# A change to a kernel

A Trainium2 kernel in raw Bass. Each change is traced through the code before it is run; then its result is given, and at the end why.

## The inputs

From the reference program:

~~~python
D_MODEL = 1024
BATCH = 1
SEQ = 256
DEPTH = 2
CHUNK = 64
Q_BLOCK = 128
N_HEADS = 4
HEAD_DIM = 128
BRANCH_W = N_HEADS * HEAD_DIM
RET_DK = HEAD_DIM
RET_DV = HEAD_DIM
GLA_DK = HEAD_DIM // 2
GLA_DV = HEAD_DIM
GLA_LOWRANK = 16
GLA_TAU = 16.0
FOX_D = HEAD_DIM
N_BRANCH = 3
D_FF = 2816
CONV_W = 3
ROPE_BASE = 10000.0
EPS = 1e-6
IN_SPLITS = (
    N_HEADS * RET_DK, N_HEADS * RET_DK, N_HEADS * RET_DV, N_HEADS * RET_DV,
    N_HEADS * GLA_DK, N_HEADS * GLA_DK, N_HEADS * GLA_DV, GLA_LOWRANK, N_HEADS * GLA_DV,
    N_HEADS * FOX_D, N_HEADS * FOX_D, N_HEADS * FOX_D, N_HEADS,
)
IN_W = sum(IN_SPLITS)
F32 = jnp.float32
D_PLE = 256
N_EVEN = (DEPTH + 1) // 2
N_ODD = DEPTH // 2
A_HEADS = 8
A_KV_HEADS = 2
A_GROUP = A_HEADS // A_KV_HEADS
A_HEAD_DIM = 64
A_WIDTH = A_HEADS * A_HEAD_DIM
A_KV_WIDTH = A_KV_HEADS * A_HEAD_DIM
A_WINDOW = 128
A_PREV_CHUNKS = A_WINDOW // CHUNK
B_WIDTH = 512
B_BLOCKS = 8
B_BLOCK = B_WIDTH // B_BLOCKS
B_CONV = 4
RG_C = 8.0
def setup_inputs(seed=0):
    out = dict(first_inputs(seed))
    for name, value in second_inputs(seed + 1).items():
        if name != "x":
            out[name + "_2"] = value
    return out
def setup_inputs(seed=0):
    import zlib
    import numpy as np
    out = dict(_drawn_inputs(seed))
    spreads = {}
    factors = {'norm1_g': 6.695,
     'norm2_g': 7.818,
     'b_gla_a': 8.0,
     'b_fox_f': 8.0,
     'ret_norm_g': 8.0,
     'gla_norm_g': 8.0,
     'q_norm_g': 8.0,
     'k_norm_g': 8.0,
     'b_mg': 8.0,
     'b_conv': 8.0,
     'ple_bg_2': 8.0,
     'a_sinks_2': 8.0,
     'b_conv_b_2': 4.963,
     'b_ba_2': 64.0,
     'b_bx_2': 49.691,
     'c_norm_g_2': 25.766}
    for name, (base, spread) in spreads.items():
        noise = np.random.default_rng([zlib.crc32(name.encode()), seed]).standard_normal(out[name].shape)
        drawn = base * np.exp(spread * noise) if base else spread * noise
        out[name] = jnp.asarray(drawn.astype(out[name].dtype))
    for name, factor in factors.items():
        out[name] = (out[name] * factor).astype(out[name].dtype)
    return out
~~~

## The kernel

This version passes the check below. Parts that the changes do not touch are left out, as marked.

~~~python
import math
from contextlib import ExitStack
import numpy as np
import concourse.bass as bass
from concourse import mybir
P = 128
T = 256
D = 1024
KD = D // P
DEPTH = 2
FF = 2816
KF = FF // P
HEADS = 4
CH = 64
TT = T // P
EPS = 1e-6
LN_EPS = 1e-5
ALPHA = (2.0 * DEPTH) ** 0.25
NEG = -1e30
A_HEADS = 8
C_HEADS = 8
# ... lines 22 to 30 stand in the diff
F32 = mybir.dt.float32
F32R = mybir.dt.float32r
ACT = mybir.ActivationFunctionType
# ... lines 34 to 64 stand in the diff
        out.append((f"wo{l}", KD, range(KD), "k"))
        for m in range(0, KF, 2):
            if m == 0:
                out.append((f"up_first{l}", KD, range(4), "k"))
# ... lines 69 to 75 stand in the diff
            out.append((f"f{f}_first{l}", KD, range(4), "k"))
            for m in range(2, KF, 2):
                out.append((f"f{f}g{l}", KD, range(m, m + 2), "m"))
                out.append((f"f{f}u{l}", KD, range(m, m + 2), "m"))
            out.append((f"f{f}d{l}", KF, range(KD), "k"))
            if f == 1 and l == 0:
                out.append(("aq", KD, range(4), "k"))
                out.append(("ak", KD, range(1), "m"))
                out.append(("av", KD, range(1), "k"))
                out.append(("abx", KD, range(4), "m"))
                out.append(("abg", KD, range(4), "m"))
                out.append(("abo", KD, range(KD), "k"))
            if f == 1 and l == 1:
                out.append(("cq", KD, range(4), "k"))
                out.append(("cab", KD, range(1), "m"))
                for n, m in (("ck", 0), ("cv", 0), ("cq", 4), ("ck", 4), ("cv", 4)):
                    out.append((n, KD, range(m, m + 4), "m"))
                out.append(("cz", KD, range(KD), "m"))
# ... lines 94 to 111 stand in the diff
        sizes += [(f"b_ada{l}", 48), (f"norm1_g{l}", KD), (f"norm2_g{l}", KD), (f"b_gla{l}", 2),
                  (f"b_fox{l}", 1), (f"ret_g{l}", 4), (f"gla_g{l}", 1), (f"q_g{l}", 1),
                  (f"k_g{l}", 1), (f"b_mg{l}", 24), (f"w_conv{l}", 3 * KF), (f"b_conv{l}", KF)]
# ... lines 115 to 118 left out
    out, at = {}, 0
# ... lines 120 to 128 left out
def widths(table):
    return sum(w for _, w in table)
def columns(table):
    out, at = {}, 0
# ... lines 133 to 136 left out
class Signal:
    def __init__(self, sem):
        self.sem, self.value, self.reached, self.counted = sem, 0, {}, False
# ... lines 140 to 145 left out
    def __getitem__(self, key):
        key = key if isinstance(key, tuple) else (key,)
        return self.sem, (self.reached[key] if self.counted else self.reached.get(key, 1))
    def newest(self):
        return self.sem, self.value
    def again(self):
        self.value, self.counted = 0, True
class Counting:
    def wait_ge(self, *a):
        return self
    def then_inc(self, *a):
        return self
# ... lines 158 to 161 left out
    def activation(self, *a, **k):
        return self
    def tensor_tensor(self, *a, **k):
        return self
# ... lines 166 to 171 left out
    def tensor_tensor_reduce(self, *a, **k):
        return self
# ... lines 174 to 185 left out
class Area:
    def __init__(self, work, at=0):
        self.work, self.at = work, at
    def get(self, *shape):
        n = math.prod(shape)
        assert self.at + n <= WORK, (self.at, n)
        a = self.work[:, self.at:self.at + n]
        self.at += n
        if len(shape) == 2:
            a = a.rearrange("p (a b) -> p a b", a=shape[0])
        return a
# ... lines 197 to 207 left out
    for _ in main:
        finished.add(next(filler, None))
def until(filler, finished, name):
    while name not in finished:
        step = next(filler, "end")
        if step == "end":
            break
        finished.add(step)
def drive_c(decays, chains, filler, finished):
    weave(decays, filler, finished)
    while "cv4" not in finished:
        next(chains[0], None)
        finished.add(next(filler, None))
    for _ in chains[1]:
        next(chains[0], None)
    for _ in chains[0]:
        pass
    until(filler, finished, "all")
FILL_ONE = [("small", 0, None), ("rk", 0, None), ("rk", 2, "rk"), ("rv", "tokens", "rv"), ("rg", 0, None),
            ("rg", 2, "rg"), ("gq", 0, "gq"), ("gk", 0, "gk"), ("gv", "tokens", "gv"), ("gg", 0, None),
            ("gg", 2, "gg"), ("fq", 0, None), ("fq", 2, "fq"), ("fk", 0, None), ("fk", 2, "fk"),
            ("fv", "tokens", "fv")]
# ... lines 230 to 232 left out
CONV_C = [("cq", 0), ("cq", 2)] + [(n, m) for n, m, _ in FILL_C if n != "cz"]
ENDS = ("wo0", "down0", "wo1", "down1", "f1d0", "abo", "pg0", "f1d1", "cwo", "pg1")
def ffn_blocks(f, l):
    first = f"f{f}_first{l}"
    return [((first, 0), (first, 2)) if m == 0 else ((f"f{f}g{l}", m), (f"f{f}u{l}", m)) for m in range(0, KF, 2)]
def conv_blocks(l):
# ... lines 239 to 265 stand in the diff
        elif name in ("down0", "f1d0", "f1d1") and k >= KF - ahead_of[name]:
            slots = range(BASE_SLOTS, CUT_SLOTS)
        elif "_first" in name and not name.startswith("f1"):
            slots = [*range(BASE_SLOTS), 6, 7]
        slot = min(slots, key=lambda i: used[i])
# ... lines 271 to 300 stand in the diff
            return ctx.enter_context(nc.sbuf_tensor(name, shape, dt))
        def semaphore(name):
            return ctx.enter_context(nc.semaphore(name))
        W = Signal(semaphore("weights_multiplied"))
        M = Signal(semaphore("products_done"))
        HI = Signal(semaphore("weights_rounded"))
        LO = Signal(semaphore("weights_remaindered"))
        S = Signal(semaphore("scalar_results"))
        V = Signal(semaphore("vector_results"))
        ADA_DONE = Signal(semaphore("modulations_done"))
        raw_ready = [semaphore(f"raw_ready{i}") for i in range(RAW_SLOTS)]
# ... lines 312 to 314 left out
        x_tok = sb("x_tok", [P, TT, D])
        h_hi = sb("h_hi", [P, KD, T], F32R)
# ... lines 317 to 323 stand in the diff
        base = sb("base", [P, widths(BASE)])
        mods = [sb(f"mod{l}", [P, ADA]) for l in range(2)]
        col = sb("col", [P, 64])
        stats = sb("stats", [P, 40])
        with ExitStack() as beneath:
            below = 0
            for i in range(0, len(EXTRA_SLOTS), 2):
                beneath.enter_context(nc.sbuf_tensor(f"beneath{i}", [P, EXTRA_SLOTS[i] - below], F32))
                for j in range(i, i + 2):
                    for c, name in ((cut_hi, "cut_hi"), (cut_lo, "cut_lo")):
                        c.append(beneath.enter_context(nc.sbuf_tensor(f"{name}{BASE_SLOTS + j}", [P, CUT_TILES, P],
                                                                      F32R))[:, :, :])
                below = EXTRA_SLOTS[i + 1] + 2 * CUT_TILES * P
        work = sb("work", [P, WORK])
# ... lines 338 to 342 left out
        def vcol(name, i=0, n=1, rows=P):
            a, _ = vec_at[name]
# ... lines 345 to 348 left out
        def part(pair, first, n):
            return pair[0][:, first:first + n, :], pair[1][:, first:first + n, :]
        def two_of(x, m):
            return x[:, m:m + 2, :]
        c_row = work[:, WORK - D:WORK]
# ... lines 354 to 376 left out
        one.at = columns(TAB1)
        one.wa2 = ar.get(256)
        one_start = ar.at
        one.rq, one.rk, one.rv, one.rg = ar.get(4, T), ar.get(4, T), ar.get(2, 512), ar.get(4, T)
        one.gq, one.gk, one.gv, one.gg = ar.get(2, T), ar.get(2, T), ar.get(2, 512), ar.get(4, T)
        one_end = ar.at
        one.fq, one.fk, one.fv = ar.get(4, T), ar.get(4, T), ar.get(2, 512)
# ... lines 384 to 402 left out
        ab.S, ab.E, ab.small, ab.sc = ar.get(2048), ar.get(2048), ar.get(64), ar.get(8, 384)
# ... lines 404 to 406 left out
        cc.tab, cc.at = ar.get(widths(TABC)), columns(TABC)
# ... lines 408 to 430 left out
        for l in range(DEPTH):
# ... lines 432 to 434 left out
            HEAD_NORM["fk", l] = one.fk, heads_of(one.t_b), one.t_c, one.sel
        for half, v in enumerate(chains):
# ... lines 437 to 439 left out
        for sec, l, n in (("start", 0, 1), ("wo0", 0, 2), ("down0", 1, 1), ("wo1", 1, 2)):
            gain_of[sec], shift_of[sec] = col[:, 8 * n:8 * n + 8], mods[l][:, 24 * n - 24:24 * n - 16]
            eps_of[sec] = eps_col
        LN_SITES = {f"f{f}d{l}": (l, f - 1 + (f == 2)) for f in (1, 2) for l in range(DEPTH)}
        LN_SITES |= {"abo": (0, 1), "cwo": (1, 1)}
        for sec, (l, i) in LN_SITES.items():
            gain_of[sec], shift_of[sec] = vcol(f"ln_g{l}{i}", 0, KD), vcol(f"ln_b{l}{i}", 0, KD)
            eps_of[sec] = ln_eps_col if i == 1 else ln_eps4_col
        GATED = {f"{n}{l}": (l, 16 if n == "wo" else 40) for n in ("wo", "down") for l in range(DEPTH)}
# ... lines 449 to 452 left out
        ROWS = {sec: 16 * (n + 1) for n, sec in enumerate(("f1d0", "abo", "f2d0", "f1d1", "cwo", "f2d1"))}
        def tensor(pe):
            users, turn, seen = [None] * 8, [0], [-1]
            def take(key, signal, *freed, at=None):
                i = turn[0] % 8 if at is None else at
                turn[0] += at is None
                if users[i] is not None:
                    pe.wait_ge(*users[i][0][users[i][1]])
                users[i], bank_of[key] = (signal, freed), i
                return psum[i]
# ... lines 463 to 470 stand in the diff
                hi, lo = cut_hi[slot_of[n]][:, i, :], cut_lo[slot_of[n]][:, i, :]
# ... lines 472 to 478 stand in the diff
                elif done:
                    third.then_inc(*W(*done))
            def project(sec, pair, nk, ms, signal, *freed, operand=None):
                ms = list(ms)
                for i in range(0, len(ms), 2):
                    t = take((sec, ms[i]), signal, *freed, ms[i])
                    for j, m in enumerate(ms[i:i + 2]):
                        for k in range(nk):
                            if operand is not None and i + j == 0:
                                pe.wait_ge(*operand(k))
                            end = (sec, ms[i]) if k == nk - 1 and m == ms[i:i + 2][-1] else ()
                            tile(sec, k, m, halves(t)[:, j, :], pair, k == 0, k == nk - 1, *end)
            def project_early(sec, pair, signals, operand):
                ts = [take((sec, 2 * i), *signals[i]) for i in range(2)]
                for k in range(KD):
                    pe.wait_ge(*operand(k))
                    for m in range(4):
                        end = (sec, m - 1) if k == KD - 1 and m % 2 else ()
                        tile(sec, k, m, halves(ts[m // 2])[:, m % 2, :], pair, k == 0 and m % 2 == 0,
                             k == KD - 1 and m % 2 == 1, *end)
# ... lines 499 to 506 stand in the diff
                    hi, lo = (c[slot_of[g]][:, i:i + n, :].rearrange("p a b -> p (a b)")
                              for c in (cut_hi, cut_lo))
                    for t in range(TT):
                        x_hi, x_lo = (a[:, k, t * P:(t + 1) * P] for a in pair)
                        out = ts[t][:, 0:n * P]
# ... lines 512 to 518 stand in the diff
                        elif k == KD - 1:
                            third.then_inc(*W(sec, t))
            def rows_product(sec, pair, nk, operand, first=True):
                acc = {(t, n): take(("acc", sec, t, n), V, "x", sec, t, n) for t in range(TT) for n in range(2)}
                main = nk - ahead_of[sec]
                def products(k, t, n):
                    g = group_at(sec, k)
                    if g > seen[0]:
                        pe.wait_ge(*LO[g])
                        seen[0] = g
                    hi, lo = (c[slot_of[g]][:, 4 * n:4 * n + 4, :].rearrange("p a b -> p (a b)")
                              for c in (cut_hi, cut_lo))
                    x_hi, x_lo = (a[:, k, t * P:(t + 1) * P] for a in pair)
                    out = acc[t, n][:, :]
                    pe.matmul(out, x_hi, hi, start=first and k == 0, stop=False)
                    pe.matmul(out, x_hi, lo, start=False, stop=False)
                    third = pe.matmul(out, x_lo, hi, start=False, stop=k == nk - 1)
                    if k == nk - 1:
# ... lines 537 to 541 left out
                for k in range(main):
                    pe.wait_ge(*operand(k))
                    for t in range(TT):
# ... lines 545 to 629 left out
            def retention(l):
                pe.wait_ge(s_tab, TABLES[f"one{l}"])
                pe.wait_ge(*S[f"rk{l}", 2])
# ... lines 633 to 638 left out
                pe.wait_ge(*V["rot", l, "rk", 2])
# ... lines 640 to 647 left out
                pe.wait_ge(*S[f"rv{l}", 1])
# ... lines 649 to 661 left out
            def gla(l):
# ... lines 663 to 685 left out
                pe.wait_ge(*S[f"gv{l}", 1])
# ... lines 687 to 692 left out
            def fox(l):
# ... lines 694 to 699 left out
                pe.wait_ge(*V["hn", ("fk", l), 2])
# ... lines 701 to 714 left out
                pe.wait_ge(*S[f"fv{l}", 1])
# ... lines 716 to 752 left out
            def block(at, freed):
                sec, m = at
                t = take((sec, m), *freed)
                for j in range(2):
                    for k in range(KD):
                        end = (sec, m) if k == KD - 1 and j else ()
# ... lines 759 to 912 left out
            def p_projection(l):
                g = [group_at(f"pp{l}", k) for k in range(2)]
                pe.wait_ge(*V["h", "p", l])
                pe.wait_ge(*LO[g[1]])
# ... lines 917 to 933 left out
            def per_layer(l):
# ... lines 935 to 937 left out
                for t in range(TT):
# ... lines 939 to 942 left out
                    for k in range(KD):
# ... lines 944 to 946 left out
                        if g > seen[0]:
                            pe.wait_ge(*LO[g])
# ... lines 949 to 962 left out
                if l + 1 < DEPTH:
# ... lines 964 to 983 left out
        def scalar(act):
            cut, before = [0], []
            def go(out, in_, f, *key, bias=0.0, scale=1.0):
# ... lines 987 to 1000 stand in the diff
            def whole(key):
                return psum[bank_of[key]][:, :]
            def settle():
                while before:
                    evacuate(*before.pop(0))
            def come(sec, m, *more):
                round_weights(limit(end_of[sec, m] - 2))
                settle()
                before.append((sec, m))
                before.extend((sec, k) for k in more)
            def copy_out(sec, m, out, f=ACT.Copy):
                act.wait_ge(*W[sec, m])
                go(out, halves((sec, m))[:, 0:out.shape[1], :], f, sec, m)
            def tokens_out(sec, out, n):
                for t in range(TT):
                    act.wait_ge(*W[sec, t])
                    go(out[:, t, 0:n], whole((sec, t))[:, 0:n], ACT.Copy, sec, t)
            def evacuate(sec, m):
                name, l = (sec[:-1], int(sec[-1])) if sec[-1] in "01" else (sec, 0)
                if name in ("rq", "rk", "gq", "gk", "fq", "fk"):
                    copy_out(sec, m, two_of({"rq": one.rq, "rk": one.rk, "gq": one.gq, "gk": one.gk,
                                             "fq": one.fq, "fk": one.fk}[name], m))
                elif name in ("rg", "gg"):
                    copy_out(sec, m, two_of({"rg": one.rg, "gg": one.gg}[name], m), ACT.Silu)
                elif name in ("rv", "gv", "fv"):
                    tokens_out(sec, {"rv": one.rv, "gv": one.gv, "fv": one.fv}[name], 512)
# ... lines 1027 to 1062 left out
            def conv_c(sec, m):
# ... lines 1064 to 1069 left out
                for j in range(2):
                    go(cn[:, j, :], pd[:, j, 3:T + 3], ACT.Identity, "c_con", sec, m,
                       scale=vcol("c_conv_w", 72 + part_of * 8 + m + j))
# ... lines 1073 to 1146 left out
            def retention(l):
                for _ in range(4):
                    yield
                act.wait_ge(*V["rot", l, "rk", 2])
# ... lines 1151 to 1248 left out
            def swiglu(f, l, before_down=None):
                blocks = ffn_blocks(f, l)
# ... lines 1251 to 1408 left out
            act.activation(c_row, c_row, ACT.Silu).then_inc(*S("c_act"))
# ... lines 1410 to 1429 left out
        def vector(dve):
            cut, before = [0], []
            def tt(out, a, b, op, *key):
                dve.wait_ge(*V.newest())
                dve.tensor_tensor(out, a, b, op).then_inc(*V(*key))
            def ts(out, a, s1, op0, *key, s2=None, op1=None):
                dve.wait_ge(*V.newest())
                if op1 is None:
# ... lines 1438 to 1440 left out
            def stt(out, a, s, b, op0, op1, *key):
                dve.wait_ge(*V.newest())
                dve.scalar_tensor_tensor(out, a, s, b, op0, op1).then_inc(*V(*key))
            def reduced(out, a, op, *key):
                dve.wait_ge(*V.newest())
                dve.tensor_reduce(out, a, AX.X, op).then_inc(*V(*key))
            def inverse(out, a, *key):
                dve.wait_ge(*V.newest())
                dve.reciprocal(out, a).then_inc(*V(*key))
            def scan(out, a, b, *key):
                dve.wait_ge(*V.newest())
                dve.tensor_tensor_scan(out, a, b, 0.0, ALU.mult, ALU.add).then_inc(*V(*key))
            def fill(out, value, *key):
                if V.value:
                    dve.wait_ge(*V.newest())
                dve.memset(out, value).then_inc(*V(*key))
# ... lines 1457 to 1485 stand in the diff
                else:
                    stt(col[:, 16:24], mod[:, 32:40], 1.0, vcol(f"norm2_g{l}", 0, KD), ALU.add, ALU.mult, "mod", f"wo{l}")
# ... lines 1488 to 1491 left out
            def settle():
                while before:
                    evacuate(*before.pop(0))
            def come(sec, m, *more):
                cut_weights(limit(end_of[sec, m] - 2))
                settle()
                before.append((sec, m))
                before.extend((sec, k) for k in more)
            def evacuate(sec, m):
                name, l = (sec[:-1], int(sec[-1])) if sec[-1] in "01" else (sec, 0)
                if sec in ("cq", "ck", "cv"):
                    cn, pd = cc.con[m // 2 % 2], cc.pad[m // 2 % 2]
                    part_of = ("cq", "ck", "cv").index(sec)
                    dve.wait_ge(*S["c_con", sec, m])
                    for j in range(2):
                        for t in range(2, -1, -1):
                            stt(cn[:, j, :], pd[:, j, t:t + T], vcol("c_conv_w", 24 * t + 8 * part_of + m + j),
                                cn[:, j, :], ALU.mult, ALU.add, "c_conv", (sec, m))
                elif sec == "cab":
                    dve.wait_ge(*S["cab"])
                    ts(cc.gsum, cc.gsum, vcol("c_dt", rows=8), ALU.add, "c_rows")
# ... lines 1513 to 1516 left out
            def spread_of(sec, t):
                dve.wait_ge(*V.newest())
# ... lines 1519 to 1527 left out
            def site(sec, nk):
                if nk:
                    cut_weights(limit(group_at(sec, nk - ahead_of[sec] - 1)))
                for t in range(TT):
                    for n in range(2):
# ... lines 1533 to 1544 left out
                        if sec in eps_of:
                            dve.wait_ge(*V.newest())
# ... lines 1547 to 1575 left out
            def diagonal(sec):
                l, first = GATED[sec]
# ... lines 1578 to 1600 left out
            def softmax(tag, heads, it, bias, scale, S_, E, small, sink=None):
# ... lines 1602 to 1606 left out
                for h0 in range(0, heads, per):
                    dve.wait_ge(*M[tag, "s", it, h0])
                    v = whole((tag, "s", it, h0)).rearrange("p (h w) -> p h w", h=per)
                    stt(Sv[:, h0:h0 + per, :], v, scale, bias(h0, per, width), ALU.mult, ALU.add, tag, "s", it, h0)
# ... lines 1611 to 1613 left out
                if sink is not None:
                    tt(mx, mx, sink, ALU.max)
                    tt(ex, sink, mx, ALU.subtract, tag, "sink", it)
                tt(Sv, Sv, bl(mx, width), ALU.subtract, tag, "sub", it)
                yield
                dve.wait_ge(*S[tag, "exp", it])
                reduced(sm, Ev, ALU.add)
                if sink is not None:
                    tt(sm, sm, ex, ALU.add)
                inverse(sm, sm)
                tt(Ev, Ev, bl(sm, width), ALU.mult, tag, "p", it)
                yield
                for i in range(0, heads * (it + 1), 4):
                    yield
# ... lines 1628 to 1635 stand in the diff
                t1 = heads_of(one.t_a)
                dve.wait_ge(s_tab, TABLES[f"one{l}"])
                for name, x, s in (("rq", one.rq, 1.0), ("rk", one.rk, P ** -0.5)):
                    for h in range(0, 4, 2):
# ... lines 1640 to 1643 left out
                        tt(x[:, h:h + 2, :], x[:, h:h + 2, :], t1[:, h:h + 2, :], ALU.add, "rot", l, name, h)
# ... lines 1645 to 1655 left out
                dve.wait_ge(*S[f"rg{l}", 2])
                gated("ret", l, lambda h: vcol(f"ret_g{l}", h), one.rg, 0)
                yield
            def gla(l):
# ... lines 1660 to 1690 left out
                dve.wait_ge(*S[f"gg{l}", 2])
                gated("gla", l, lambda h: vcol(f"gla_g{l}"), one.gg, 4)
                yield
            def fox(l):
                lf, t1 = one.t_a[0:4, 0:T], one.t_a[0:4, T:2 * T]
                cum, ncum = one.rows[0:4, :], one.rows2[0:4, :]
                ts(lf, one.rows[0:4, :], vcol(f"b_fox{l}", rows=4), ALU.add, "fox_z", l)
# ... lines 1698 to 1702 left out
                for name, x, g, s in (("fq", one.fq, f"q_g{l}", P ** -0.5), ("fk", one.fk, f"k_g{l}", 1.0)):
# ... lines 1704 to 1712 left out
                for it in range(TT):
# ... lines 1714 to 1718 left out
                    remainder(g_lo[:, 8 + h:10 + h, :], o[:, h:h + 2, :], g_hi[:, 8 + h:10 + h, :], "branch", "fox", l, h)
                yield
# ... lines 1721 to 1731 stand in the diff
                weave(retention(l), filler, finished)
                until(filler, finished, "gg")
# ... lines 1734 to 1744 left out
                for m in range(0, KD, 2):
                    for n in range(3):
                        sec = f"br{l}_{n}"
                        cut_weights(limit(end_of[sec, m] - 2))
# ... lines 1749 to 1751 left out
                        if n:
                            tt(acc, acc, own, ALU.add, "acc", l, m)
# ... lines 1754 to 1756 left out
            def conv_ffn(l):
                for n in range(2):
                    fill(ffn.pad[n][:, :, 0:2], 0.0, "conv_zero", l)
                blocks = conv_blocks(l)
                for n, (u, g) in enumerate(blocks):
                    pd, cv = ffn.pad[n % 2], ffn.con[n % 2]
                    cut_weights(limit(end_of[g] - 2))
                    dve.wait_ge(*S["conv", l, n])
                    for j in range(2):
                        f = 2 * n + j
# ... lines 1767 to 1774 stand in the diff
                    dve.wait_ge(*W[g])
                    dve.wait_ge(*S["u", l, n])
# ... lines 1777 to 1780 left out
                if l + 1 < DEPTH:
                    modulated(l + 1, 0, 16)
                site(f"down{l}", KF)
            def swiglu(f, l, before_down=None):
                blocks = ffn_blocks(f, l)
                for n, (g, u) in enumerate(blocks):
                    cut_weights(limit(end_of[u]))
# ... lines 1788 to 1792 left out
                if before_down is not None:
# ... lines 1794 to 1861 left out
            def mixer_c():
# ... lines 1863 to 1892 left out
                def chain(half):
# ... lines 1894 to 1955 left out
                    for j in range(0, 4, 2):
# ... lines 1957 to 1961 left out
                        tt(z, hi, lo, ALU.add)
# ... lines 1963 to 1972 left out
            def per_layer(l):
                sec = f"pg{l}"
                cut_weights(limit(group_at(f"pp{l}", 1)))
                for t in range(TT):
                    for n in range(2):
# ... lines 1978 to 1980 left out
                        tt(part_x, part_x, s, ALU.add, "x", sec, t, n)
                if l + 1 < DEPTH:
                    features(sec, pair_of[sec])
# ... lines 1984 to 1990 stand in the diff
            for at in range(n_stages):
                if at == 0:
# ... lines 1993 to 2007 left out
        def gpsimd(pool):
# ... lines 2009 to 2011 left out
            for at in range(n_stages):
# ... lines 2013 to 2031 left out
                elif at in (6, 9):
# ... lines 2033 to 2035 left out
                    pool.dma_start(norm.rows, ins["ln_rows"][3 * l + 2]).then_inc(s_rows, 16)
                    pool.wait_ge(*V["h", "p", l])
# ... lines 2038 to 2052 stand in the diff
            sp.dma_start(out_ap, x_tok[:, :, :]).then_inc(s_out, 16)
            sp.wait_ge(s_out, 16)
        for program in (tensor, scalar, vector):
            program(Counting())
        for signal in (W, M, HI, LO, S, V, ADA_DONE):
            signal.again()
        block = ctx.enter_context(nc.Block())
        @block.tensor
        def _(e):
            tensor(e)
        @block.scalar
        def _(e):
            scalar(e)
        @block.vector
        def _(e):
            vector(e)
        @block.gpsimd
        def _(e):
            gpsimd(e)
        @block.sync
        def _(e):
            sync(e)
def pack_vectors(i):
    at, n = vector_columns()
    out = np.zeros((P, n), np.float32)
# ... lines 2078 to 2100 left out
def matrices(i):
    out = {}
    splits = [512, 512, 512, 512, 256, 256, 512, 16, 512, 512, 512, 512, 4]
    edges = np.cumsum([0] + splits)
    def beside(a, b):
        return np.concatenate([a[:, :2 * P], b[:, :2 * P]], 1)
    for l in range(DEPTH):
        w = i["w_in"][l]
        parts = [w[:, a:b] for a, b in zip(edges[:-1], edges[1:])]
        for name, part in zip(("rq", "rk", "rv", "rg", "gq", "gk", "gv", "lr", "gg", "fq", "fk", "fv", "ff"), parts):
            out[f"{name}{l}"] = part
        small = np.zeros((D, P), np.float32)
        small[:, 0:4] = out[f"ff{l}"]
        small[:, 32:48] = out[f"lr{l}"]
        out[f"small{l}"] = small
        out[f"ada{l}"] = i["w_ada"][l]
        out[f"mg{l}"] = i["w_mg"][l]
        for n in range(3):
            out[f"br{l}_{n}"] = i["w_br"][l, n]
        out[f"wo{l}"], out[f"up{l}"], out[f"down{l}"] = i["w_o"][l], i["w_up"][l], i["w_down"][l]
        out[f"up_first{l}"] = beside(i["w_up"][l], i["w_up"][l][:, FF:])
        for f in (1, 2):
            out[f"f{f}g{l}"], out[f"f{f}u{l}"], out[f"f{f}d{l}"] = (
                i[f"ffn{f}_wg_2"][l], i[f"ffn{f}_wu_2"][l], i[f"ffn{f}_wd_2"][l])
            out[f"f{f}_first{l}"] = beside(i[f"ffn{f}_wg_2"][l], i[f"ffn{f}_wu_2"][l])
        out[f"pg{l}"], out[f"pp{l}"] = i["ple_wg_2"][l], i["ple_wp_2"][l]
    w = i["ab_w_in_2"][0]
    heads = np.array([h for c in range(4) for h in (c, c + 4)])
    perm = (heads[:, None] * 64 + np.arange(64)[None, :]).reshape(-1)
    out["aq"], out["ak"], out["av"] = w[:, perm], w[:, 512:640], w[:, 640:768]
    out["abx"], out["abg"] = w[:, 768:1280], w[:, 1280:1792]
    out["abo"] = i["ab_w_out_2"][0][np.concatenate([perm, np.arange(512, 1024)])]
    w = i["c_w_in_2"][0]
    for n, name in enumerate(("cq", "ck", "cv", "cz")):
        out[name] = w[:, n * D:(n + 1) * D]
    small = np.zeros((D, P), np.float32)
    small[:, 0:8], small[:, 32:40] = w[:, 4096:4104], w[:, 4104:4112]
    out["cab"] = small
# ... lines 2139 to 2151 stand in the diff
    for name, (a, w) in columns(table).items():
        v = parts[name]
        out[:v.shape[0], a:a + w] = v.reshape(v.shape[0], w)
    return out
def tables():
# ... lines 2157 to 2160 left out
    half = P // 2
    freq = (10000.0 ** (-np.arange(half, dtype=np.float32) / half)).astype(np.float32)
    ang = (t.astype(np.float32)[None, :] * freq[:, None]).astype(np.float32)
    cos, sin = np.cos(ang), np.sin(ang)
    swap = np.zeros((P, P))
    swap[(i + half) % P, i] = 1.0
    decay = np.zeros((P, HEADS, 384))
    gla = np.zeros((P, 384))
    for jt in range(TT):
        key, qs = jt * P + i[:, None], t[None, jt * P:]
        seen = key // CH <= qs // CH
        at = slice(0, T) if jt == 0 else slice(T, 384)
# ... lines 2173 to 2176 left out
    causal = np.concatenate([np.zeros((P, P)), np.where(i[:, None] >= j[None, :], 0.0, NEG)], 1)
    sel = np.zeros((P, C_HEADS, P))
# ... lines 2179 to 2197 left out
def arrays_of(i):
    out_c = np.ascontiguousarray(np.broadcast_to(i["c"].reshape(1, D), (P, D)))
    def blocks(x):
# ... lines 2201 to 2220 left out
def make(nc, arrays, stages=None):
# ... lines 2222 to 2235 left out
~~~

## The check

Each version is built for the chip and then run in the instruction-level simulator with its race detector on. The run must end, and the outputs must be finite and agree with the reference within bounds. A version can fail by a data race, a semaphore race, a deadlock, NaN or inf, wrong values, a read of memory that it has not written, or a refusal by the build. The simulator fills memory that was never written with NaN and refuses most reads of bytes that still belong to an earlier tile.

## Change 1, to the kernel above

~~~diff
--- before.py
+++ after.py
@@ -22,9 +22,8 @@
 LEVELS = 7
 WORK = 19900
 TILE = P * P
-DMA_TILES = 16
 CUT_TILES = 8
-RAW_SLOTS = 3
+RAW_SLOTS = 6
 BASE_SLOTS = 4
 EXTRA_SLOTS = (5648, 7696, 13840, 15888)
 CUT_SLOTS = BASE_SLOTS + len(EXTRA_SLOTS)
@@ -34,31 +33,16 @@
 ALU = mybir.AluOpType
 AX = mybir.AxisListType
 ADA = 48
-ADA_STEP = 2
-ADA_BESIDE = ("rq", "rk", "rv", "rg", "gk", "gv", "gg", "fq", "fk", "fv")
-def ada_beside(name):
-    if name not in ADA_BESIDE:
-        return range(0)
-    at = 16 + ADA_STEP * ADA_BESIDE.index(name)
-    return range(at, at + ADA_STEP)
-def ada_in_gates(m):
-    at = 16 + ADA_STEP * (len(ADA_BESIDE) + m // 4)
-    return range(at, at + ADA_STEP) if m % 4 == 2 else range(0)
-def ada_in_ffn(l, m):
-    return range(m, m + 2) if l + 1 < DEPTH and m < 16 else range(0)
+ADA_FROM = {"rq0": (0, 16, 48, 2), "up_first0": (1, 0, 16, 3), "rq1": (1, 16, 48, 2)}
 def sections():
     out = []
     for l in range(DEPTH):
-        if l == 0:
-            out.append((f"ada{l}", KD, range(0, 16), "raw"))
         for name, blocks, how in (("rq", 4, "k"), ("small", 1, "m"), ("rk", 4, "m"), ("rv", 4, "k"), ("rg", 4, "m"),
                                   ("gq", 2, "m"), ("gk", 2, "m"), ("gv", 4, "k"), ("gg", 4, "m"),
                                   ("fq", 4, "m"), ("fk", 4, "m"), ("fv", 4, "k")):
             out.append((f"{name}{l}", KD, range(blocks), how))
-            out.append((f"ada{l}", KD, ada_beside(name), "raw"))
         for m in range(0, 24, 2):
             out.append((f"mg{l}", KD, range(m, m + 2), "m"))
-            out.append((f"ada{l}", KD, ada_in_gates(m), "raw"))
         for m in range(0, KD, 2):
             for n in range(3):
                 out.append((f"br{l}_{n}", 4, range(m, m + 2), "m"))
@@ -69,7 +53,6 @@
             else:
                 out.append((f"up{l}", KD, range(m, m + 2), "m"))
                 out.append((f"up{l}", KD, range(KF + m, KF + m + 2), "m"))
-            out.append((f"ada{l + 1}", KD, ada_in_ffn(l, m), "raw"))
         out.append((f"down{l}", KF, range(KD), "k"))
     for l in range(DEPTH):
         for f in (1, 2):
@@ -94,18 +77,25 @@
                 out.append(("cwo", KD, range(KD), "k"))
         out.append((f"pp{l}", 2, range(KD), "k"))
         out.append((f"pg{l}", KD, range(KD), "k"))
-    return [x for x in out if len(x[2])]
-def weight_order():
-    order, raw = [], None
+    return out
+def weight_loads():
+    groups = []
     for name, nk, ms, how in sections():
-        if raw is not None and raw != (how == "raw"):
-            order += [None] * (-len(order) % DMA_TILES)
-        raw = how == "raw"
-        if how == "k":
-            order += [(name, k, m, True) for k in range(nk) for m in ms]
-        else:
-            order += [(name, k, m, not raw) for m in ms for k in range(nk)]
-    return order + [None] * (-len(order) % DMA_TILES)
+        tiles = [(name, k, m) for k in range(nk) for m in ms] if how == "k" else [(name, k, m) for m in ms for k in range(nk)]
+        groups += [tiles[i:i + CUT_TILES] for i in range(0, len(tiles), CUT_TILES)]
+    def ada(l, m):
+        return [(f"ada{l}", k, m) for k in range(KD)]
+    waiting, every, since = [], 1, 0
+    out = [ada(0, m) for m in range(16)]
+    for g in groups:
+        if g[0][1:] == (0, 0) and g[0][0] in ADA_FROM:
+            l, first, last, every = ADA_FROM[g[0][0]]
+            waiting, since = waiting + [(l, m) for m in range(first, last)], 0
+        out.append(g)
+        since += 1
+        if waiting and since % every == 0:
+            out.append(ada(*waiting.pop(0)))
+    return out
 def vector_columns():
     sizes = []
     for l in range(DEPTH):
@@ -239,27 +229,23 @@
     first = f"up_first{l}"
     return [((first, 0), (first, 2)) if m == 0 else ((f"up{l}", m), (f"up{l}", KF + m)) for m in range(0, KF, 2)]
 def build(nc, ins, out_ap, stages):
-    order = weight_order()
+    loads = weight_loads()
     if stages is not None:
-        end = max(i for i, t in enumerate(order) if t is not None and t[0] == ENDS[stages - 1])
-        order = order[:(end // DMA_TILES + 1) * DMA_TILES]
+        end = max(i for i, tiles in enumerate(loads) if tiles[0][0] == ENDS[stages - 1])
+        loads = loads[:end + 1]
     n_stages = len(ENDS) if stages is None else stages
     vec_at, n_vec = vector_columns()
-    per_load = DMA_TILES // CUT_TILES
-    n_loads = len(order) // DMA_TILES
-    split_groups = [g for g in range(n_loads * per_load)
-                    if any(t is not None and t[3] for t in order[g * CUT_TILES:(g + 1) * CUT_TILES])]
-    place = {g: n for n, g in enumerate(split_groups)}
-    at_tile = {t[:3]: p for p, t in enumerate(order) if t is not None}
-    ends_group = {max(p for p in range(g * CUT_TILES, (g + 1) * CUT_TILES) if order[p] is not None)
-                  for g in split_groups}
+    groups = [tiles for tiles in loads if not tiles[0][0].startswith("ada")]
+    load_of = [s for s, tiles in enumerate(loads) if not tiles[0][0].startswith("ada")]
+    group_of = {s: n for n, s in enumerate(load_of)}
+    ada_of = {s: (int(tiles[0][0][-1]), tiles[0][2]) for s, tiles in enumerate(loads) if tiles[0][0].startswith("ada")}
+    at_tile = {t: (n, i) for n, tiles in enumerate(groups) for i, t in enumerate(tiles)}
     ahead_of = {"f1d0": 4, "f1d1": 4, "f2d0": 4, "f2d1": 4, "down0": 4, "down1": 4, "wo0": 2, "wo1": 2, "abo": 2,
                 "cwo": 2, "pg0": KD, "pg1": KD}
     wide = {f"f{f}{n}{l}" for f in (1, 2) for n in ("_first", "g", "u", "d") for l in range(DEPTH)}
     wide |= {f"{n}{l}" for n in ("up_first", "up", "down", "pp", "pg") for l in range(DEPTH)}
     slot_of, prior, used = [], [], [-1] * CUT_SLOTS
-    for n, g in enumerate(split_groups):
-        name, k = next(t[:2] for t in order[g * CUT_TILES:(g + 1) * CUT_TILES] if t is not None)
+    for n, ((name, k, _), *_) in enumerate(groups):
         slots = range(CUT_SLOTS)
         if name not in wide:
             slots = range(BASE_SLOTS)
@@ -271,30 +257,24 @@
         slot_of.append(slot)
         prior.append(used[slot])
         used[slot] = n
-    raw_loads = [s for s in range(n_loads) if any(t is not None and not t[3]
-                                                  for t in order[s * DMA_TILES:(s + 1) * DMA_TILES])]
     def limit(done):
-        load = split_groups[done] // per_load if done >= 0 else -1
-        raw_next = next((s for s in raw_loads if s > load), n_loads)
         n = done
-        while (n + 1 < len(split_groups) and prior[n + 1] <= done
-               and split_groups[n + 1] // per_load <= raw_next + RAW_SLOTS - 1):
+        while n + 1 < len(groups) and prior[n + 1] <= done:
             n += 1
         return n
     def group_at(sec, k):
-        return place[at_tile[sec, k, 0] // CUT_TILES]
+        return at_tile[sec, k, 0][0]
     end_of = {}
     for name, nk, ms, how in sections():
-        if how == "raw" or (name, nk - 1, ms[-1]) not in at_tile:
+        if (name, nk - 1, ms[-1]) not in at_tile:
             continue
         ms = list(ms)
-        last = place[at_tile[name, nk - 1, ms[-1]] // CUT_TILES]
+        last = at_tile[name, nk - 1, ms[-1]][0]
         if how == "k":
             end_of[name, "tokens"] = end_of[name, 0] = end_of[name, 2] = last
         else:
             for i in range(0, len(ms), 2):
-                m = ms[min(i + 1, len(ms) - 1)]
-                end_of[name, ms[i]] = place[at_tile[name, nk - 1, m] // CUT_TILES]
+                end_of[name, ms[i]] = at_tile[name, nk - 1, ms[min(i + 1, len(ms) - 1)]][0]
     ctx = ExitStack()
     with ctx:
         def sb(name, shape, dt=F32):
@@ -317,7 +297,7 @@
         h_lo = sb("h_lo", [P, KD, T], F32R)
         g_hi = sb("g_hi", [P, KF, T], F32R)
         g_lo = sb("g_lo", [P, KF, T], F32R)
-        raw = [sb(f"raw{i}", [P, DMA_TILES, P]) for i in range(RAW_SLOTS)]
+        raw = [sb(f"raw{i}", [P, CUT_TILES, P]) for i in range(RAW_SLOTS)]
         cut_hi = [sb(f"cut_hi{i}", [P, CUT_TILES, P], F32R)[:, :, :] for i in range(BASE_SLOTS)]
         cut_lo = [sb(f"cut_lo{i}", [P, CUT_TILES, P], F32R)[:, :, :] for i in range(BASE_SLOTS)]
         vec = sb("vec", [P, n_vec])
@@ -463,8 +443,7 @@
             def halves(t):
                 return t[:, :].rearrange("p (a t) -> p a t", a=2)
             def tile(sec, k, m, out, pair, first, last, *done):
-                p = at_tile[sec, k, m]
-                n, i = place[p // CUT_TILES], p % CUT_TILES
+                n, i = at_tile[sec, k, m]
                 if n > seen[0]:
                     pe.wait_ge(*LO[n])
                     seen[0] = n
@@ -472,7 +451,7 @@
                 pe.matmul(out, hi, pair[0][:, k, :], start=first, stop=False)
                 pe.matmul(out, hi, pair[1][:, k, :], start=False, stop=False)
                 third = pe.matmul(out, lo, pair[0][:, k, :], start=False, stop=last)
-                if p in ends_group:
+                if i == CUT_TILES - 1:
                     third.then_inc(*W("group", n))
                     if done:
                         W.also(*done)
@@ -499,8 +478,7 @@
             def project_tokens(sec, pair, n):
                 ts = [take((sec, t), S, sec, t) for t in range(TT)]
                 for k in range(KD):
-                    p = at_tile[sec, k, 0]
-                    g, i = place[p // CUT_TILES], p % CUT_TILES
+                    g, i = at_tile[sec, k, 0]
                     if g > seen[0]:
                         pe.wait_ge(*LO[g])
                         seen[0] = g
@@ -512,7 +490,7 @@
                         pe.matmul(out, x_hi, hi, start=k == 0, stop=False)
                         pe.matmul(out, x_lo, hi, start=False, stop=False)
                         third = pe.matmul(out, x_hi, lo, start=False, stop=k == KD - 1)
-                        if t == TT - 1 and p + n - 1 in ends_group:
+                        if t == TT - 1 and i + n == CUT_TILES:
                             third.then_inc(*W("group", g))
                             if k == KD - 1:
                                 W.also(sec, t)
@@ -987,14 +965,12 @@
                 act.wait_ge(*S.newest())
                 act.activation(out, in_, f, bias=bias, scale=scale).then_inc(*S(*key))
             def round_weights(upto):
-                while cut[0] <= min(upto, len(split_groups) - 1):
-                    n = cut[0]
-                    s, half = divmod(split_groups[n], per_load)
+                while cut[0] <= min(upto, len(groups) - 1):
+                    n, s = cut[0], load_of[cut[0]]
                     act.wait_ge(raw_ready[s % RAW_SLOTS], 16 * (s // RAW_SLOTS + 1))
                     if prior[n] >= 0:
                         act.wait_ge(*W["group", prior[n]])
-                    act.activation(cut_hi[slot_of[n]], raw[s % RAW_SLOTS][:, half * CUT_TILES:(half + 1) * CUT_TILES, :],
-                                   ACT.Copy).then_inc(*HI(n))
+                    act.activation(cut_hi[slot_of[n]], raw[s % RAW_SLOTS][:, :, :], ACT.Copy).then_inc(*HI(n))
                     cut[0] += 1
             def halves(key):
                 return psum[bank_of[key]][:, :].rearrange("p (a t) -> p a t", a=2)
@@ -1457,29 +1433,28 @@
             def remainder(out, value, hi, *key):
                 tt(out, value, hi.bitcast(F32), ALU.subtract, *key)
             def cut_weights(upto):
-                while cut[0] <= min(upto, len(split_groups) - 1):
-                    n = cut[0]
-                    s, half = divmod(split_groups[n], per_load)
-                    dve.wait_ge(*HI[n])
-                    dve.tensor_tensor(cut_lo[slot_of[n]],
-                                      raw[s % RAW_SLOTS][:, half * CUT_TILES:(half + 1) * CUT_TILES, :],
-                                      cut_hi[slot_of[n]].bitcast(F32), ALU.subtract).then_inc(*LO(n))
+                while cut[0] < len(loads) and group_of.get(cut[0], -1) <= upto:
+                    s = cut[0]
+                    if s in ada_of:
+                        modulate(s, *ada_of[s])
+                    else:
+                        n = group_of[s]
+                        dve.wait_ge(*HI[n])
+                        dve.tensor_tensor(cut_lo[slot_of[n]], raw[s % RAW_SLOTS][:, :, :],
+                                          cut_hi[slot_of[n]].bitcast(F32), ALU.subtract).then_inc(*LO(n))
                     cut[0] += 1
-            def modulate(l, blocks):
-                for m in blocks:
-                    p = at_tile[f"ada{l}", 0, m]
-                    s, i = p // DMA_TILES, p % DMA_TILES
-                    w = raw[s % RAW_SLOTS][:, i:i + KD, :].rearrange("p a b -> p (a b)")
-                    dve.wait_ge(raw_ready[s % RAW_SLOTS], 16 * (s // RAW_SLOTS + 1))
-                    dve.wait_ge(*V.newest())
-                    dve.wait_ge(*S["c_act"])
-                    if ADA_DONE.value:
-                        dve.wait_ge(*ADA_DONE.newest())
-                    dve.tensor_tensor_reduce(out=w, in0=w, in1=c_row, scale=1.0, scalar=0.0, op0=ALU.mult,
-                                             op1=ALU.add, accum_out=mods[l][:, m:m + 1]).then_inc(*ADA_DONE(l, m))
+            def modulate(s, l, m):
+                w = raw[s % RAW_SLOTS][:, :, :].rearrange("p a b -> p (a b)")
+                dve.wait_ge(raw_ready[s % RAW_SLOTS], 16 * (s // RAW_SLOTS + 1))
+                dve.wait_ge(*V.newest())
+                dve.wait_ge(*S["c_act"])
+                if ADA_DONE.value:
+                    dve.wait_ge(*ADA_DONE.newest())
+                dve.tensor_tensor_reduce(out=w, in0=w, in1=c_row, scale=1.0, scalar=0.0, op0=ALU.mult, op1=ALU.add,
+                                         accum_out=mods[l][:, m:m + 1]).then_inc(*ADA_DONE(l, m))
             def modulated(l, first, n):
                 mod = mods[l]
-                dve.wait_ge(*ADA_DONE.newest())
+                dve.wait_ge(*ADA_DONE[l, first + n - 1])
                 tt(mod[:, first:first + n], mod[:, first:first + n], vcol(f"b_ada{l}", first, n), ALU.add)
                 if first == 0:
                     stt(col[:, 8:16], mod[:, 8:16], 1.0, vcol(f"norm1_g{l}", 0, KD), ALU.add, ALU.mult, "mod", "down0" if l else "start")
@@ -1628,8 +1603,6 @@
             def filling_one(l):
                 for name, m, done in FILL_ONE:
                     come(f"{name}{l}", m)
-                    if done is not None:
-                        modulate(l, ada_beside(name))
                     if name != "small":
                         yield done
             def retention(l):
@@ -1721,11 +1694,9 @@
             def filling_gates(l):
                 for m in range(0, 24, 2):
                     come(f"mg{l}", m)
-                    modulate(l, ada_in_gates(m))
                     yield
             def mixer_one(l):
                 come(f"rq{l}", 0, 2)
-                modulate(l, ada_beside("rq"))
                 finished, filler = set(), filling_one(l)
                 until(filler, finished, "rv")
                 settle()
@@ -1767,8 +1738,6 @@
                         stt(cv[:, j, :], pd[:, j, 1:T + 1], vcol(f"w_conv{l}", KF + f), cv[:, j, :], ALU.mult, ALU.add)
                         stt(cv[:, j, :], pd[:, j, 0:T], vcol(f"w_conv{l}", f), cv[:, j, :], ALU.mult, ALU.add,
                             "conv", l, n)
-                    if l + 1 < DEPTH:
-                        modulate(l + 1, ada_in_ffn(l, 2 * n))
                     if n == 8:
                         diagonal(f"down{l}")
                     cut_weights(limit(end_of[g]))
@@ -1984,7 +1953,7 @@
                     cut_weights(limit(group_at(sec, KD - 1)))
             for c, value in ((eps_col, EPS), (ln_eps_col, LN_EPS), (one_col, 1.0), (ln_eps4_col, 4 * LN_EPS)):
                 fill(c, value, "consts")
-            modulate(0, range(16))
+            cut_weights(-1)
             dve.wait_ge(s_in, 32)
             dve.wait_ge(s_x, 16)
             modulated(0, 0, 16)
@@ -2038,15 +2007,10 @@
                     pool.dma_start(ple.row, ins["ple_rows"][l]).then_inc(s_p, 16)
         def sync(sp):
             sp.dma_start(c_row, ins["c_row"]).then_inc(s_c, 16)
-            for s in range(n_loads):
+            for s in range(len(loads)):
                 if s >= RAW_SLOTS:
                     free = s - RAW_SLOTS
-                    tiles = [t for t in order[free * DMA_TILES:(free + 1) * DMA_TILES] if t is not None]
-                    if tiles[-1][3]:
-                        sp.wait_ge(*LO[max(place[g] for g in range(free * per_load, (free + 1) * per_load)
-                                           if g in place)])
-                    else:
-                        sp.wait_ge(*ADA_DONE[int(tiles[-1][0][-1]), tiles[-1][2]])
+                    sp.wait_ge(*(ADA_DONE[ada_of[free]] if free in ada_of else LO[group_of[free]]))
                 sp.dma_start(raw[s % RAW_SLOTS][:, :, :], ins["stream"][s]).then_inc(raw_ready[s % RAW_SLOTS], 16)
             sp.wait_ge(*S.newest())
             sp.wait_ge(*V.newest())
@@ -2139,13 +2103,12 @@
     out["cwo"] = i["c_w_out_2"][0]
     return out
 def pack_stream(i):
-    order, mats = weight_order(), matrices(i)
-    out = np.zeros((len(order) // DMA_TILES, P, DMA_TILES, P), np.float32)
-    for n, t in enumerate(order):
-        if t is not None:
-            name, k, m, split = t
+    loads, mats = weight_loads(), matrices(i)
+    out = np.zeros((len(loads), P, CUT_TILES, P), np.float32)
+    for s, tiles in enumerate(loads):
+        for n, (name, k, m) in enumerate(tiles):
             block = mats[name][k * P:(k + 1) * P, m * P:(m + 1) * P]
-            out[n // DMA_TILES, :, n % DMA_TILES, :] = block if split else block.T
+            out[s, :, n, :] = block.T if name.startswith("ada") else block
     return out
 def lay(table, parts):
     out = np.zeros((P, widths(table)), np.float32)
~~~

### Trace

1. The diff, hunk by hunk.
- Constants: `DMA_TILES` goes; `RAW_SLOTS` 3 becomes 6.
- `sections()` loses its ada entries; `ADA_FROM` sets where ada loads start and how often they come.
- `weight_loads()` returns loads of 8 tiles, either one weight group or one ada column block.
- `build` makes `groups`, `load_of`, `group_of`, `ada_of`, `at_tile`; `limit` loses its raw-load cap.
- `raw` becomes six tensors of 8 tiles.
- `tile` and `project_tokens` detect a group's end by `i == CUT_TILES - 1` and `i + n == CUT_TILES`.
- `round_weights` and `cut_weights` go by whole load; ada work moves inside `cut_weights`.
- `modulated` waits on `ADA_DONE[l, first + n - 1]`.
- Explicit `modulate` calls go; `sync` and `pack_stream` follow the new loads.

2. Is every group full? The end test needs 8 tiles. rq: 8*4=32. small, ak, av, cab: 8. gq, an mg pair, an up pair: 16. A br pair: 4*2=8. wo: 64. down: 22*8=176. pp: 16. All divide by 8, and `pack_stream` writes tile n of load s at `out[s, :, n, :]`, matching `at_tile`.

3. Does the last issued tile of each group have i=7? "m" order: k=7 gives i=7; for br, m+1 with k=3 gives 7. "k" order with four columns: odd k and m=3 gives 4+3=7. `project_tokens` with n=4: i is 0 or 4, and 4+4=8. For av, n=1: k=7 gives 7+1=8. `rows_product` sections have one k per group, 8 blocks, and that function is unchanged. The increments of `W("group", n)` fall where they did.

4. Space: 3*16*128*4 = 24576 bytes before, 6*8*128*4 = 24576 after. Three more semaphores, against the 256 on the core, of which some are reserved.

5. Start of the ring. Loads 0..15 are ada(0, 0..15). `cut_weights(-1)`: `group_of.get(s, -1)` is -1 for loads 0..15, so all are modulated; load 16 is group 0, 0 <= -1 fails, stop. Load 6 waits `ADA_DONE[(0, 0)]`, load 7 (0, 1), and so on. `modulate` waits `S["c_act"]` and `raw_ready[s % 6]` at 16*(s//6+1). Load 15: slot 3, value 48, the third DMA into it. One outstanding DMA per semaphore, since load s waits for the release of s-6, so no partial count is shared.

6. Are raw bytes reused safely? For a group, ScalarE reads raw (HI), VectorE waits `HI[n]`, reads raw, raises LO; `sp` waits `LO[group_of[free]]`, which covers both readers. For ada, the in-place `tensor_tensor_reduce` raises `ADA_DONE(l, m)` and `sp` waits exactly that key. Closed by the `sp.wait_ge(*(ADA_DONE[...] ... LO[...]))` line.

7. Are the ada columns 16..47 complete before use? Groups per layer from rq: 4+1+4+4+4+2+2+4+4+4+4+4 = 41, then gates 24, making 65. With every=2, column 16 follows relative group 1 and column 47 follows group 63. `come(mg, 22)` cuts `limit(64-2)`. With four base slots prior[n]=n-4, so limit(62)=66, past group 63 and its ada. The call of `modulated` for these columns is left out. The old last modulate stood after that same `come`, so a call after the gates finds them all recorded in program order.

8. Could `modulated(1, 0, 16)` wait for something VectorE has not reached, a self-deadlock? From up_first0: 4 groups, then 10 blocks of 4, so 44 before down0. With every=3, column 15 follows relative group 47, which is down0's k=3. `modulated` stands before `site("down0")`, so this is a real danger. The last cut before it is `cut_weights(limit(end_of[g]))` at n=10, with end 43. Slots for `up` and for down0 at k<18 are all eight and least recently used; the first trip takes 6, 7, two base slots, 4, 5, the other two base slots, then cycles, so prior[n]=n-8. Group 51 has prior 43, group 52 has 44, so limit(43)=51. Loads through group 51 include ada(1,15). The tick exists before the wait. The margin is four groups.

9. Does that cut itself block? VectorE waits HI up to 51; ScalarE waits W of prior up to 43, the last products of the current block; TensorE needs LO up to 43, cut earlier in order. No cycle on the printed lines.

10. Does any ada remain queued into the next start point? The 0-list empties at 64 groups of 65, the 1-list at 48 of 66, the rq1 list at 64 of 65. `every` and `since` never disturb a nonempty list.

11. ScalarE runs ahead without the cap: can it need a load that VectorE has not freed while VectorE waits on ScalarE? VectorE consumes trailing adas eagerly. Six loads then hold at least four groups: g,a,g,g,a,g for every=2; the every=3 worst case is also at least four. The old ring of three 16-tile loads gave four when one was raw, and fewer after a half-used load. Base sections: `come` asks up to end+2, so one call moves at most 4 groups. First rq0: both versions ask groups 0..5 with only 0..3 in the ring. In the up region each printed cut advances two groups, and ada is now taken in load order by VectorE, so the cap's old purpose is gone. ScalarE's matching calls are partly left out.

12. Entering up_first0: at `limit(wo group 5)`, wo 6,7, up_first 0..3 and up 0,1 qualify, then prior wo6 stops it. The old cap lay beyond that, so the extra slots under `work` are not written sooner.

13. Is `c_row` still alive? Its bytes start at column 18876; the highest extra slot ends at 15888+2048=17936. Old ada work for layer 1 ran until its last gates; the new ends no later. Columns of `mods` written early are disjoint from those `modulated` rewrites, and modulates are chained by `ADA_DONE.newest()`, so the last column's tick covers all earlier ones.

14. `modulated` still orders its read of mods by a semaphore; the Trainium skill's VectorE page says that the DRAIN after each op does not make a same-engine read-after-write safe, and here `dve.wait_ge(*ADA_DONE[l, first + n - 1])` supplies the wait.

15. Weighing: no fault is met on the printed lines. The riskiest new access is the read of `mods[1][:, 0:16]` before down0, closed by `cut_weights(limit(end_of[g]))` reaching group 51. The residue is a deadlock from unseen ScalarE call order. The forecast is a pass.

Verdict before the run: it passes the check (chance of passing: 87 in 100).

### Result

The version passed the check.

## Why change 1 passed

A near version deadlocked:

~~~text
DeadlockException: Deadlock detected!
simulate(): machine quiescent with 37 timeline(s) still parked — deadlock:
  core 0 I-16005: parked on SemWait { wait: SyncWait { sync_type: semaphore, id: 105, ant_name: Some("vector_results"), wait_mode: sem_ge_imm, wait_value: Some(10), wait_reg: None }, receive_overhead_ns: 4 }
  core 0 I-20050: parked on SemWait { wait: SyncWait { sync_type: semaphore, id: 106, ant_name: Some("modulations_done"), wait_mode: sem_ge_imm, wait_value: Some(16), wait_reg: None }, receive_overhead_ns: 11 }
[cut]
~~~

From that version to this one:

~~~diff
--- before.py
+++ after.py
@@ -1434,5 +1434,5 @@
                 tt(out, value, hi.bitcast(F32), ALU.subtract, *key)
             def cut_weights(upto):
-                while cut[0] < len(loads) and group_of.get(cut[0], 0) <= upto:
+                while cut[0] < len(loads) and group_of.get(cut[0], -1) <= upto:
                     s = cut[0]
                     if s in ada_of:
~~~

The easiest place to break is the start. `weight_loads()` puts ada loads 0 to 15 before group 0. The change replaces `modulate(0, range(16))` by `cut_weights(-1)`, so those 16 columns are reduced only if the loop condition accepts a load that is no group. `group_of.get(cut[0], -1) <= upto` gives -1 <= -1 for loads 0 to 15 and 0 <= -1 for load 16. `modulated(0, 0, 16)` then waits on `ADA_DONE[l, first + n - 1]`, whose 16 increments are already issued.

With default 0 the test is 0 <= -1 and the call does nothing. VectorE then waits for `modulations_done` at 16. Every `modulate` stands behind that wait on the same engine, so the count stays 0. The message shows this wait. `sync` is held too: load 6 needs `ADA_DONE` of (0, 0). The wait for `vector_results` at 10 is likely a consumer of the first VectorE results; the message names no engine.

The deciding rule comes from the code: an in-order engine must issue the increments before the wait that needs them. The message confirms it. Elsewhere `upto` is at least 0 and both defaults accept ada loads alike, so layer 1's columns 0 to 15 are reached in both: `limit(43)` is 51, and column 15 follows group 47, counted from `up_first0`.

On a chip. No chip run of this version is shown, and a pass in the simulator leaves that open.

The trace in hindsight. The forecast was right. Step 5 decided it, running `cut_weights(-1)` over loads 0 to 15 and stopping at load 16. Step 8 recounts correctly (44 groups, column 15 after group 47, limit 51).

Step 11 is false in "so one call moves at most 4 groups": `come("rq0", 0, 2)` calls `limit(1)`, which is 5, so it moves six groups, 0 to 5, as the step's next sentence itself implies. No deadlock follows, because VectorE frees the ring in load order.

Steps 7 and 11 rested partly on left-out lines: the layer call of `modulated` for columns 16 to 47, and ScalarE's matching calls. The pass settles both doubts for the simulator. Step 15 ranked the layer 1 columns as riskiest, while the near version broke at the start.

To carry over. When explicit calls are folded into a loop driven by an upper bound, evaluate the loop condition for the first call with its smallest bound, including the default for missing keys, and check that it issues the increments that the next wait on that engine needs.
